# A change to a kernel

A Trainium2 kernel in raw Bass. Each change is traced through the code before it is run; then its result is given, and at the end why.

## The inputs

From the reference program:

~~~python
D_MODEL = 1024
BATCH = 1
SEQ = 1024
DEPTH = 1
N_HEADS = 8
HEAD_DIM = 64
V_HEAD_DIM = 2 * HEAD_DIM
ATTN_QK_WIDTH = 2 * N_HEADS * HEAD_DIM
ATTN_V_WIDTH = N_HEADS * V_HEAD_DIM
Q_BLOCK = 128
POOL_WINDOWS = (2, 4, 8, 16)
POOL_GROUPS = len(POOL_WINDOWS)
POOL_GROUP_DIM = 128
POOL_WIDTH = POOL_GROUPS * POOL_GROUP_DIM
N_BRANCHES = 2
IN_WIDTH = 2 * ATTN_QK_WIDTH + ATTN_V_WIDTH + POOL_WIDTH + N_BRANCHES * D_MODEL
PEER_HEADS = 8
PEER_KEYS = 128
PEER_EXPERTS = PEER_KEYS * PEER_KEYS
PEER_QUERY_DIM = 256
PEER_HALF = PEER_QUERY_DIM // 2
PEER_TOPK = 16
PEER_CHUNK = 128
DN_ALPHA = (2.0 * DEPTH) ** 0.25
DN_BETA = (8.0 * DEPTH) ** -0.25
LN_EPS = 1e-5
kernel_name = "hybrid_diffattn_pool_peer_deepnorm"
_drawn_inputs = setup_inputs
def setup_inputs(seed: int = 0) -> dict:
    key = jax.random.key(seed)
    ks = jax.random.split(key, 22)
    n = lambda k, shape, s: jax.random.normal(k, shape, jnp.float32) * s
    L, D = DEPTH, D_MODEL
    return {
        "x": n(ks[0], (BATCH, SEQ, D), 1.0),
        "w_in": n(ks[1], (L, D, IN_WIDTH), D ** -0.5),
        "b_gate": n(ks[2], (L, N_BRANCHES * D), 0.01),
        "lambda_q1": n(ks[3], (L, HEAD_DIM), 0.1),
        "lambda_k1": n(ks[4], (L, HEAD_DIM), 0.1),
        "lambda_q2": n(ks[5], (L, HEAD_DIM), 0.1),
        "lambda_k2": n(ks[6], (L, HEAD_DIM), 0.1),
        "subln_g": 1.0 + n(ks[7], (L, V_HEAD_DIM), 0.02),
        "w_attn_proj": n(ks[8], (L, ATTN_V_WIDTH, D), ATTN_V_WIDTH ** -0.5 * DN_BETA),
        "pool_w": n(ks[9], (L, POOL_GROUPS, POOL_GROUP_DIM, POOL_GROUP_DIM), POOL_GROUP_DIM ** -0.5),
        "pool_scale": 1.0 + n(ks[10], (L, POOL_WIDTH), 0.02),
        "w_pool_proj": n(ks[11], (L, POOL_WIDTH, D), POOL_WIDTH ** -0.5 * DN_BETA),
        "w_out": n(ks[12], (L, D, D), D ** -0.5 * DN_BETA),
        "ln1_g": 1.0 + n(ks[13], (L, D), 0.02),
        "ln1_b": n(ks[14], (L, D), 0.01),
        "peer_wq": n(ks[15], (L, D, PEER_HEADS * PEER_QUERY_DIM), D ** -0.5),
        "peer_subkeys": n(ks[16], (L, PEER_HEADS, 2, PEER_KEYS, PEER_HALF), PEER_HALF ** -0.5),
        "peer_u": n(ks[17], (L, PEER_EXPERTS, D), D ** -0.5),
        "peer_v": n(ks[18], (L, PEER_EXPERTS, D), DN_BETA),
        "ln2_g": 1.0 + n(ks[19], (L, D), 0.02),
        "ln2_b": n(ks[20], (L, D), 0.01),
    }
def setup_inputs(seed=0):
    import zlib
    import numpy as np
    out = dict(_drawn_inputs(seed))
    spreads = {}
    factors = {'b_gate': 7.396,
     'lambda_q1': 3.446,
     'lambda_k1': 2.922,
     'lambda_q2': 33.45,
     'subln_g': 4.057,
     'pool_scale': 3.931,
     'ln2_g': 8.029,
     'ln2_b': 16.718}
    for name, (base, spread) in spreads.items():
        noise = np.random.default_rng([zlib.crc32(name.encode()), seed]).standard_normal(out[name].shape)
        drawn = base * np.exp(spread * noise) if base else spread * noise
        out[name] = __import__('jax').numpy.asarray(drawn.astype(out[name].dtype))
    for name, factor in factors.items():
        out[name] = (out[name] * factor).astype(out[name].dtype)
    return out
~~~

## The kernel

This version passes the check below. Parts that the changes do not touch are left out, as marked.

~~~python
import itertools
from contextlib import ExitStack
import numpy as np
import concourse.bass as bass
from concourse import mybir
F32 = mybir.dt.float32
I32 = mybir.dt.int32
U32 = mybir.dt.uint32
ACT = mybir.ActivationFunctionType
ALU = mybir.AluOpType
AX = mybir.AxisListType
P = 128
T = 1024
D = 1024
TT = T // P
DC = D // P
HALF = 512
# ... lines 18 to 22 left out
RH = 8
NK = 128
TOPK = 16
ALPHA = 2.0 ** 0.25
# ... lines 27 to 34 left out
SLOTS = RH * TOPK
RING = 8
# ... lines 37 to 48 left out
LAST_SLOT = SLOTS * TT
GTS = (2, 3, 3)
NG = len(GTS)
# ... lines 52 to 128 left out
def chunks(g, k):
    keys = (tile_of(g, k) + 1) * P
    return [min(HALF, keys - begin) for begin in range(0, keys, HALF)]
TURNS = [0] + list(itertools.accumulate(len(chunks(g, k)) for g in range(NG) for k in range(NSTEPS[g])))
def turn_no(g, k, c):
    return TURNS[STEP0[g] + k] + c
def score_no(g, k, c, wh):
    return 2 * turn_no(g, k, c) + wh
def pool_steps(g, i):
    return (1 if g in (0, NG - 1) else 2) + (i + 1) + (2 if g == 0 else 0)
POOL_STEPS = [0] + list(itertools.accumulate(pool_steps(g, i) for g in range(NG) for i in range(NP)))
def merged(*streams):
    heads = [[next(stream, None), stream] for stream in streams]
    while True:
        live = [head for head in heads if head[0] is not None]
        if not live:
            return
        head = min(live, key=lambda item: item[0])
        yield head[0]
        head[0] = next(head[1], None)
def woven(stream):
    due = [next(stream, None)]
    def advance(slot):
        while due[0] is not None and due[0] <= slot:
            due[0] = next(stream, None)
    return advance
def all_stages(stage):
    return merged(*(stage(g) for g in range(NG)))
# ... lines 157 to 163 stand in the diff
DVE_SUMS = list(itertools.accumulate(1 if by_vector(t) else 0 for t in range(LAST_SLOT)))
BASED = [n for n in range(TT) if any(by_vector(t) for t in range(SLOTS * n, SLOTS * (n + 1)))]
class Place:
    def __init__(self, nc):
        self.nc = nc
    def __call__(self, name, kib, shape, dtype=F32):
        return self.nc.alloc_sbuf_tensor_at(name, shape, dtype, offset=int(BASE + kib * KB))
def turned_at(g, i):
    return unit_at(g, i) + (4, 3, 5)[g]
def score_chunk_at(g, k, c):
    return step_at(g, k) + SCORE_GAP[g] * c
def lent(slot):
    return slot >= 78 and 14 <= slot % SLOTS < 118
def values_lent(g, k):
    return g > 0 and lent(step_at(g, k) + DO_VALUES[g])
def output_lent(g, k):
    return g > 0 and lent(step_at(g, k) + DO_OT[g])
def scores_behind(g, k):
    at = step_at(g, k) + DO_OT[g]
    return sum(2 for j in range(NSTEPS[g]) for c in range(len(chunks(g, j))) if score_chunk_at(g, j, c) <= at) + score_no(
        g, 0, 0, 0)
def output_behind(g, k):
    at = [j for j in range(NSTEPS[g]) if not output_lent(g, j) and step_at(g, j) + DO_OT[g] < step_at(g, k)]
    return STEP0[g] + at[-1] + 1 if g and at else 0
def last_lent(n, is_lent, offset):
    uses = [STEP0[g] + k for g in range(1, NG) for k in range(NSTEPS[g])
            if is_lent(g, k) and (step_at(g, k) + offset[g]) // SLOTS == n]
# ... lines 191 to 195 left out
def build(nc, ctx, a, ident, k_scr, v_scr, b_scr, y_scr, s_scr, out):
    at = Place(nc)
# ... lines 198 to 203 left out
    bias = [at(f"bias{g}", (165, 38.5, 46.5)[g], [P, T]) for g in range(NG)]
# ... lines 205 to 208 left out
    aT = [[at(f"aT0{u}", 183 + u, [P, KTS[0] * P]) for u in range(2)],
          [at(f"aT1{c}", 50 + 2 * c, [P, (HALF, P)[c]]) for c in range(2)],
          [at(f"aT2{c}", 50.5 + 2 * c, [P, HALF]) for c in range(2)]]
# ... lines 212 to 223 left out
    wo = [[at(f"wo{g}{c}", (range(105, 137, 4), (0, 4, 8, 12, 16, 24, 28, 32), (12, 16, 30, 34, 38, 57.5, 61.5, 65.5))[g][c],
              [P, D]) for c in range(DC)] for g in range(NG)]
    xs = [at(f"xs{g}", (153, 36, 69.5)[g], [P, D]) for g in range(NG)]
    ytok = [at(f"ytok{u}", 181 + 4 * u, [P, D]) for u in range(2)]
    zn = [ytok, [ytok[0]] + [at(f"zn1{u}", 40 + 4 * u, [P, D]) for u in range(2)],
          [ytok[1]] + [at(f"zn2{u}", 77 + 4 * u, [P, D]) for u in range(2)]]
    gb1 = [at(f"gb1{g}", (189, 68, 0)[g], [P, 2, D]) for g in range(NG)]
    yT = [[at(f"yT{g}{half}", ((74, 78), (52.5, 95), (46.5, 24))[g][half], [P, DC // 2, WS[g]]) for half in range(2)]
          for g in range(NG)]
    wq = [[at(f"wq{g}{r}", ((82, 86), (48, 76), (8, 42))[g][r], [P, D]) for r in range(2)] for g in range(NG)]
    wq_early = [at(f"wq_early{r}", 65 + 4 * r, [P, D]) for r in range(2)]
# ... lines 235 to 240 left out
    lam_in = at("lam_in", 62, [P, 4, DH])
    lam_t = at("lam_t", 63, [P, 2, DH])
    st_a = at("st_a", 104, [P, 64])
    mx, nmx, den, ssq, rstd_a = st_a[:, 0:4], st_a[:, 4:6], st_a[:, 6:8], st_a[:, 21:23], st_a[:, 23:25]
    rden = [st_a[:, 32 + 2 * i:34 + 2 * i] for i in range(4)]
    ms, mhalf_a, neglam, o_gain, le, lexp, ratio = (st_a[:, 25:27], st_a[:, 13:14], st_a[:, 14:15], st_a[:, 15:16],
                                                 st_a[:, 16:18], st_a[:, 18:20], st_a[:, 20:21])
    tail = at("tail", 104.25, [P, PG, PAD])
    bg = at("bg", 104.5, [P, 2 * DC])
    psc = at("psc", 104.5625, [P, PG])
    count = at("count", 104.625, [P, PAD])
    icount = at("icount", 104.6875, [P, PAD], I32)
    st1 = at("st_c", 104.75, [P, 20])
    stats1, mv1, rstd1, nmr1, var1, mhalf1 = (st1[:, 0:12], st1[:, 12:14], st1[:, 14:15], st1[:, 15:16], st1[:, 16:17],
                                              st1[:, 17:18])
    ring = [at(f"ring{r}", 105 + 8 * r, [P, 2 * D]) for r in range(RING)]
    s = [at(f"s{i}", 169 + i, [P, 2, NK]) for i in range(SBUFS)]
    s2 = at("s2", 173, [P, 2, NK])
    cand = at("cand", 174, [P, CAND])
    cand2 = at("cand2", 175, [P, CAND])
    hot = at("hot", 175, [P, TOPK, TOPK])
    diag = [at(f"diag{i}", 176 + 0.5 * i, [P, P]) for i in range(DIAGS)]
    best = at("best", 178, [P, RH, TOPK])
    gate = at("gate", 178.5, [P, RH, TOPK])
    idx = at("idx", 179, [P, SLOTS], U32)
# ... lines 266 to 273 stand in the diff
    topf = at("topf", 205.25, [P, 2, TOPK])
    ab = at("ab", 205.375, [P, 2, TOPK], U32)
    abf = at("abf", 205.5, [P, 2, TOPK])
    rc = at("rc", 205.625, [P, 2, TOPK])
    besti = at("besti", 205.75, [P, TOPK], U32)
    i16 = at("i16", 205.8125, [P, TOPK])
    i16_raw = at("i16_raw", 205.875, [P, TOPK], I32)
    esum = at("esum", 206, [P, RH])
    st = at("st_e", 206.125, [P, 20])
    stats, mv, rstd, nmr, var, mhalf = (st[:, 0:12], st[:, 12:14], st[:, 14:15], st[:, 15:16], st[:, 16:17],
                                        st[:, 17:18])
    ps = [ctx.enter_context(nc.psum_tensor(f"w_ps{i}", [P, HALF], F32)) for i in range(4)]
    o_ps = [[ctx.enter_context(nc.psum_tensor(f"r_o{u}{half}", [P, HALF], F32)) for half in range(2)] for u in range(2)]
    def gate_at(g, j):
        if g == 0:
            return gates_0[:, j]
        part = (gates_1, gates_2)[g - 1]
        first = (4, 2)[g - 1]
        if j < first:
            return part[0][:, j]
        return part[1][:, j - first] if j < NGATE - 2 else part[2][:, j - NGATE + 2]
    def unit_bank(g, i):
        return ps[i % 2] if g == 0 else ps[0]
    def pool_bank(g, i):
        return ps[2 + i % 2] if g == 0 else ps[3]
    def score_bank(g, wh):
        return o_ps[0][wh] if g == 0 else ps[1 + wh]
    def turn_bank(g, k):
        return ps[2 + k % 2] if g == 0 else ps[3]
    def value_bank(g, k):
        if values_lent(g, k):
            return o_ps[((step_at(g, k) + DO_VALUES[g]) // SLOTS + 1) % 2][0]
        return o_ps[1][0] if g == 0 else ps[3]
    def out_bank(g, k):
        if output_lent(g, k):
            return o_ps[((step_at(g, k) + DO_OT[g]) // SLOTS + 1) % 2][1]
        return o_ps[1][1] if g == 0 else ps[2]
    def branch_bank(g, n, which):
        return o_ps[n % 2][which] if g == 0 else ps[2 * (n % 2) + which]
    def mix_bank(g, half):
        return o_ps[0][half] if g == 0 else ps[half]
    def flip_bank(g, half):
        return o_ps[1][half] if g == 0 else ps[2 + half]
    def query_bank(g):
        return o_ps[1][0] if g == 0 else ps[1]
    def compare_bank(g):
        return o_ps[1][1] if g == 0 else ps[2]
    def sem(name):
        return ctx.enter_context(nc.semaphore("r_" + name))
    consts, lam_loaded, lam_exp, lam_step, bias_made, bias_in, small_in, pw_in = (
        sem("consts"), sem("lam_loaded"), sem("lam_exp"), sem("lam_step"), sem("bias_made"),
        [sem(f"bias_in{g}") for g in range(NG)], sem("small_in"), [sem(f"pw_in{g}") for g in range(NG)])
    x_in, x_all_in = [sem(f"x_in{c}") for c in range(DC)], [sem(f"x_all_in{g}") for g in range(1, NG)]
    w_in = [[sem(f"w_in{g}{k}") for k in range(RAWS)] for g in range(NG)]
    unit, evac, v_turned, v_copied = sem("unit"), sem("evac"), sem("v_turned"), sem("v_copied")
    k_saved, v_saved, k_back, v_back = (
        [sem("k_saved0"), sem("k_saved1")], [sem("v_saved0"), sem("v_saved1")],
        [sem("k_back0"), sem("k_back1")], [sem("v_back0"), sem("v_back1")])
    s_ready, logit_done, bias_step, mx_ready, e_ready, mix_step, a_ready = (
        sem("s_ready"), sem("logit_done"), sem("bias_step"), sem("mx_ready"), sem("e_ready"), sem("mix_step"),
        sem("a_ready"))
    a_turned, aT_copied, o_done, o_copied, ssq_ready, root_step, rstd_a_ready, on_ready, on_turned, o_ready = (
        sem("a_turned"), sem("aT_copied"), sem("o_done"), sem("o_copied"), sem("ssq_ready"), sem("root_step"),
        sem("rstd_a_ready"), sem("on_ready"), sem("on_turned"), sem("o_ready"))
    p_step, p_done, pm_unit, pm_scaled = sem("p_step"), sem("p_done"), sem("pm_unit"), sem("pm_scaled")
    c0_in, c_in = [sem(f"c0_in{n}") for n in range(DC)], [sem("c_in0"), sem("c_in1")]
    c_unit, gated, merge_done = sem("c_unit"), sem("gated"), sem("merge_done")
    wo_in, gb1_in = [sem(f"wo_in{c}") for c in range(DC)], sem("gb1_in")
    xs_in, mixed, z1_ready = sem("xs_in"), sem("mixed"), sem("z1_ready")
    stat1, rstd1_ready, nmr1_ready, zn_ready, y1_scaled, y1_ready, y1_out, tr_ready, tr_copied = (
        sem("stat1"), sem("rstd1_ready"), sem("nmr1_ready"), sem("zn_ready"), sem("y1_scaled"), sem("y1_ready"),
        sem("y1_out"), sem("tr_ready"), sem("tr_copied"))
    k_in, wq_in, q_unit, q_copied, scored, s_copied, s_stored = (
        sem("k_in"), [sem("wq_in0"), sem("wq_in1")], sem("q_unit"), sem("q_copied"), sem("scored"), sem("s_copied"),
        [sem("s_stored0"), sem("s_stored1")])
    wq_early_in = [sem("wq_early_in0"), sem("wq_early_in1")]
    s_in, s_used = [sem(f"s_in{i}") for i in range(SBUFS)], sem("s_used")
    table = sem("table")
    step, exp_in, exp_out, inverted, gate_ready, idx_ready = (sem("step"), sem("exp_in"), sem("exp_out"),
                                                              sem("inverted"), sem("gate_ready"), sem("idx_ready"))
    diag_ready, summed, vsummed, joined = sem("diag_ready"), sem("summed"), sem("vsummed"), sem("joined")
    z_based, bg_halved, s_direct = sem("z_based"), sem("bg_halved"), sem("s_direct")
    row_in = [sem(f"row_in{r}") for r in range(RING)]
    dotted, gelu_out, coef_ready = sem("dotted"), sem("gelu_out"), sem("coef_ready")
# ... lines 358 to 364 stand in the diff
    def y_of(n):
        if n < T0S[2]:
            return ytok[n % 2]
        return zn[2][n - T0S[2]]
    def branch_weights(g, n):
        return wc[0][n] if g == 0 else wc[g][n % 2]
    def query_weights(g, hp):
        return wq_early[hp - 2] if g == 0 and hp in (2, 3) else wq[g][hp % 2]
    def query_count(g, hp):
        return 16 * (hp // 2 + (0 if hp >= 4 else 1)) if g == 0 else 16 * (HP // 2 * g + hp // 2)
    @block.sync
    def _(sp):
        def units(g):
            for i in range(UNITS):
                if i < RAWS:
                    yield (T_A[0] - 60 + (2 if i else 0), EARLY + 1, norm_at(1, GTS[1]) + 9)[g]
                    if g == NG - 1 and i == 0:
                        sp.wait_ge(mixed, 2 * KTS[g - 1])
                else:
                    yield unit_at(g, i - RAWS) + 3
                    sp.wait_ge(unit, UNITS * g + i - RAWS + 1)
                kind, j = SEQ[i]
                sp.dma_start(w_raw[g][i % RAWS][:], a["w_in"][FIRST_OF[kind] + j]).then_inc(w_in[g][i % RAWS], 16)
        def tokens(g):
            yield (T_A[0] - 59, EARLY, norm_at(1, GTS[1]) + 8)[g]
# ... lines 390 to 403 left out
            if g == 0:
                yield unit_at(0, 2)
                sp.wait_ge(bias_made, 2)
                sp.dma_start(b_scr, bias[0][:]).then_inc(bias_in[0], 16)
                sp.dma_start(gb[:, 0], a["ln2_g"].to_broadcast([P, D])).then_inc(gb_in, 16)
                sp.dma_start(gb[:, 1], a["ln2_b"].to_broadcast([P, D])).then_inc(gb_in, 16)
            else:
# ... lines 411 to 414 left out
                sp.dma_start(bias[g][:], b_scr).then_inc(bias_in[g], 16)
# ... lines 416 to 459 left out
        def rest(g):
# ... lines 461 to 490 left out
            for row, name in enumerate(("ln1_g", "ln1_b")):
                sp.dma_start(gb1[g][:, row], a[name].to_broadcast([P, D])).then_inc(gb1_in, 16)
# ... lines 493 to 517 left out
            rows = slice(T0S[g] + 1, KTS[g])
            for h in range(RH):
                yield score_at(g, h + 1) + 3
                sp.wait_ge(s_copied, HP * g + 2 * h + 2)
                sp.dma_start(s_scr[h, :, rows], s_out[g][h % 2][:]).then_inc(s_stored[h % 2], 16)
        def stage(g):
            parts = [units(g), tokens(g), rest(g), scoring(g)]
            if g < NG - 1:
                parts += [keys_out(g), scores_out(g)]
            if g:
                parts += [keys_back(g), values_back(g)]
            if g == 1:
                parts.append(first_norm_out())
            return merged(*parts)
        def search_in(k):
            n, h = k // RH, k % RH
            if n not in LOADED:
                return
            sp.wait_ge(s_used, k - SBUFS + 1)
            sp.wait_ge(s_stored[h % 2], 16 * (RH // 2 * (0 if n < KTS[0] else 1) + h // 2 + 1))
            sp.dma_start(s[k % SBUFS][:], s_scr[h, :, n]).then_inc(s_in[k % SBUFS], 16)
        def tokens_in(n):
            i = PARKED.index(n)
            sp.wait_ge(joined, 2 * n - 2)
            sp.wait_ge(y1_out, 16 * (i + 1))
# ... lines 543 to 549 stand in the diff
            n, k = slot // SLOTS, slot // TOPK
            advance(slot)
            if slot % TOPK == 6 and k + 3 < RH * TT:
                search_in(k + 3)
            if n + 1 in PARKED and slot % SLOTS == 20:
                tokens_in(n + 1)
# ... lines 556 to 562 stand in the diff
            nc.gpsimd.memset(pad[0][0][:, 0:PAD], 0.0).then_inc(consts, 1)
            nc.gpsimd.memset(ident[:], 0.0).then_inc(consts, 1)
            nc.gpsimd.iota(iota[:], [[1, T]], base=-(TT - 1) * P, channel_multiplier=-1).then_inc(consts, 1)
            nc.gpsimd.memset(mhalf_a, -0.5).then_inc(consts, 1)
            pool.wait_ge(consts, 4)
            nc.gpsimd.affine_select(out=ident[:], in_=ident[:], compare_op=ALU.not_equal, fill=1.0, base=0,
                                    pattern=[[-1, P]], channel_multiplier=1).then_inc(consts, 1)
            nc.gpsimd.tensor_copy(bias[0][:], iota[:]).then_inc(consts, 1)
            pool.wait_ge(consts, 6)
            nc.gpsimd.affine_select(out=bias[0][:], in_=bias[0][:], compare_op=ALU.is_ge, fill=MASK, base=(TT - 1) * P,
                                    pattern=[[-1, T]], channel_multiplier=1).then_inc(bias_made, 1)
            nc.gpsimd.iota(icount[:], [[1, PAD]], base=1, channel_multiplier=0).then_inc(consts, 1)
            nc.gpsimd.memset(mhalf1, -0.5).then_inc(consts, 1)
            nc.gpsimd.iota(i16_raw[:], [[1, TOPK]], base=0, channel_multiplier=0).then_inc(table, 1)
            nc.gpsimd.memset(mhalf, -0.5).then_inc(table, 1)
            pool.wait_ge(table, 2)
            nc.gpsimd.tensor_copy(i16[:], i16_raw[:]).then_inc(table, 1)
        def roots(g):
            for k in range(NSTEPS[g]):
                m = STEP0[g] + k
                yield step_at(g, k) + DO_ROOT[g]
                pool.wait_ge(ssq_ready, m + 1)
                own = slice(m % 2, m % 2 + 1)
                nc.gpsimd.tensor_scalar(ms[:, own], ssq[:, own], 1.0 / DV, EPS, ALU.mult, ALU.add).then_inc(root_step, 1)
                pool.wait_ge(root_step, m + 1)
                nc.gpsimd.tensor_tensor(rstd_a[:, own], ms[:, own], mhalf_a, ALU.pow).then_inc(rstd_a_ready, 1)
                pool.wait_ge(rstd_a_ready, m + 1)
                nc.gpsimd.tensor_scalar(osb_of(g, k)[:], osb_of(g, k)[:], rstd_a[:, own], None, ALU.mult).then_inc(on_ready, 1)
# ... lines 591 to 600 left out
        def root(n):
            pool.wait_ge(stat_step, 4 * n + 4)
            nc.gpsimd.tensor_tensor(rstd, var, mhalf, ALU.pow).then_inc(rstd_ready, 1)
# ... lines 604 to 606 left out
        for n in range(TT):
            for slot in range(SLOTS):
                t = SLOTS * n + slot
                if slot % TOPK == 0:
                    pool.wait_ge(idx_ready, t // TOPK + 1)
                if t >= RING:
                    if by_vector(t - RING):
                        pool.wait_ge(vsummed, DVE_SUMS[t - RING])
                    else:
                        pool.wait_ge(summed, PE_SUMS[t - RING])
                nc.gpsimd.indirect_dma_start(
                    out=ring[t % RING][:], out_offset=None, in_=a["uv"],
                    in_offset=bass.IndirectOffsetOnAxis(ap=idx[:, slot:slot + 1], axis=0)).then_inc(row_in[t % RING], 16)
                advance(t - RING)
                if n and slot == 20:
                    root(n - 1)
        root(TT - 1)
    @block.scalar
    def _(act):
        def evacuate(g, i):
# ... lines 627 to 646 left out
            else:
# ... lines 648 to 652 left out
                nc.scalar.activation(gate_at(g, j), bank, ACT.Tanh, bias=bg[:, j:j + 1], scale=0.5).then_inc(evac, 1)
# ... lines 654 to 673 left out
        def pooling(g):
            for i in range(NP):
                yield pooled_at(g, i) + 1
                act.wait_ge(pm_unit, NP * g + i + 1)
                nc.scalar.activation(pm[g][:, i], pool_bank(g, i)[:, 0:WS[g]], ACT.Copy,
                                     scale=psc[:, i:i + 1]).then_inc(pm_scaled, 1)
        def exponents(g):
            for k in range(NSTEPS[g]):
# ... lines 682 to 685 left out
                for wh in range(2):
                    nc.scalar.activation(e[g][k % 2][:, wh, 0:n], e[g][k % 2][:, wh, 0:n], ACT.Exp,
                                         bias=nmx[:, wh:wh + 1], accum_out=den[:, wh:wh + 1]).then_inc(e_ready, 1)
# ... lines 689 to 700 left out
        def transposed(g):
            for k in range(NSTEPS[g]):
# ... lines 703 to 710 left out
                nc.scalar.activation(o_all[g][:, h, j * P:(j + 1) * P], out_bank(g, k)[:, 0:P], ACT.Copy,
                                     scale=o_gain).then_inc(o_ready, 1)
# ... lines 713 to 721 left out
        def first_norms(g):
            for n in range(GTS[g]):
# ... lines 724 to 726 left out
                nc.scalar.activation(zn[g][n][:], zn[g][n][:], ACT.Identity, scale=rstd1,
                                     bias=nmr1).then_inc(zn_ready, 1)
# ... lines 729 to 752 left out
                    own = slice(p * NK, (p + 1) * NK)
                    if g < NG - 1:
                        if k >= SBUFS and p == 0:
                            act.wait_ge(s_used, k - SBUFS + 1)
                        nc.scalar.activation(s[k % SBUFS][:, p], bank[:, 0:NK], ACT.Copy).then_inc(s_direct, 1)
                        if h >= 2 and p == 0:
                            act.wait_ge(s_stored[h % 2], 16 * (RH // 2 * g + h // 2))
                        nc.scalar.activation(s_out[g][h % 2][:, :, own],
                                             bank[:, NK:GTS[g] * NK].rearrange("p (t n) -> p t n", t=GTS[g] - 1),
                                             ACT.Copy).then_inc(s_copied, 1)
                    else:
                        nc.scalar.activation(s_all[:, h, :, own],
                                             bank[:, 0:GTS[g] * NK].rearrange("p (t n) -> p t n", t=GTS[g]),
                                             ACT.Copy).then_inc(s_copied, 1)
        def stage(g):
            return merged(units(g), pooling(g), turned_out(g), transposed(g), exponents(g), head_norm(g), first_norms(g),
                          flipped(g), queries(g), scores_out(g))
        def exponent(g):
            h = g % RH
            act.wait_ge(exp_in, g + 1)
            nc.scalar.activation(gate[:, h, :], gate[:, h, :], ACT.Exp,
                                 accum_out=esum[:, h:h + 1]).then_inc(exp_out, 1)
        def shares():
            for g in range(1, RH * TT):
                yield exponent_at(g)
# ... lines 778 to 786 stand in the diff
            act.wait_ge(dotted, t + GROUP)
            if slot % TOPK == 0:
                act.wait_ge(gate_ready, t // TOPK + 1)
            nc.scalar.activation(gel[:, slot:slot + GROUP], dot[:, slot:slot + GROUP], ACT.Gelu).then_inc(gelu_out, 1)
            act.wait_ge(gelu_out, t // GROUP + 1)
            for j in range(GROUP):
                e_ = slot % TOPK + j
                nc.scalar.activation(coef[:, slot + j:slot + j + 1], gel[:, slot + j:slot + j + 1], ACT.Copy,
                                     scale=gate[:, h, e_:e_ + 1]).then_inc(coef_ready, 1)
            for j in range(GROUP):
                if by_vector(t + j):
                    continue
                u = PE_SUMS[t + j] - 1
                act.wait_ge(coef_ready, t + j + 1)
                if u >= DIAGS:
                    act.wait_ge(summed, u - DIAGS + 1)
                nc.scalar.activation(diag[u % DIAGS][:], ident[:], ACT.Copy,
                                     scale=coef[:, slot + j:slot + j + 1]).then_inc(diag_ready, 1)
        act.dma_start(bg[:], a["b_gate"]).then_inc(small_in, 16)
        act.dma_start(psc[:], a["pool_scale"]).then_inc(small_in, 16)
        for i in range(4):
            act.dma_start(lam_in[:, i, :], a[("lambda_q1", "lambda_k1", "lambda_q2", "lambda_k2")[i]].to_broadcast(
                [P, DH])).then_inc(lam_loaded, 16)
        act.dma_start(o_gain, a["subln"]).then_inc(lam_loaded, 16)
# ... lines 811 to 817 stand in the diff
        advance(-1)
        for n in range(TT):
            for slot in range(0, SLOTS, GROUP):
                coefficients(n, slot)
                if n and slot == 20:
                    normalize(n - 1)
                advance(SLOTS * n + slot + GROUP)
        normalize(TT - 1)
    @block.vector
    def _(dve):
        spread_i = i16[:].unsqueeze(1).to_broadcast([P, TOPK, TOPK])
        PER = 17
        def setup():
            dve.wait_ge(lam_loaded, 16 * 5)
            for i in range(2):
                nc.vector.tensor_tensor_reduce(lam_t[:, i, :], lam_in[:, 2 * i, :], lam_in[:, 2 * i + 1, :], 1.0, 0.0,
                                               ALU.mult, ALU.add, le[:, i:i + 1]).then_inc(lam_step, 1)
            nc.vector.tensor_scalar(o_gain, o_gain, 1.0 - LAM_INIT, None, ALU.mult).then_inc(lam_step, 1)
        def setup_2():
            dve.wait_ge(bias_made, 1)
            nc.vector.tensor_scalar(bias[0][:], bias[0][:], 1.0 / SCALE, None, ALU.mult).then_inc(bias_made, 1)
            dve.wait_ge(consts, 8)
            nc.vector.tensor_copy(count[:], icount[:]).then_inc(consts, 1)
            dve.wait_ge(consts, 9)
            nc.vector.reciprocal(count[:], count[:]).then_inc(consts, 1)
# ... lines 843 to 845 left out
            nc.vector.tensor_scalar(neglam, neglam, -LAM_INIT, None, ALU.add).then_inc(lam_step, 1)
            dve.wait_ge(lam_step, 5)
            dve.wait_ge(small_in, 32)
            nc.vector.tensor_scalar(bg[:], bg[:], 0.5, None, ALU.mult).then_inc(bg_halved, 1)
            dve.wait_ge(consts, 10)
        def pooling(g):
# ... lines 852 to 855 left out
            for i, window in enumerate(WINDOWS):
# ... lines 857 to 873 left out
                for level in range(i + 1):
# ... lines 875 to 879 left out
                    done = then(nc.vector.tensor_tensor(pad[g][dst][:, begin:], pad[g][src][:, begin:],
                                                        pad[g][src][:, begin - lag:PAD + WS[g] - lag], ALU.add))
# ... lines 882 to 886 left out
                if g == 0:
                    done = then(nc.vector.tensor_tensor(pad[g][dst][:, PAD:PAD + window], pad[g][src][:, PAD:PAD + window],
                                                        count[:, 0:window], ALU.mult))
# ... lines 890 to 895 left out
                nc.vector.scalar_tensor_tensor(pad[g][dst][:, begin:], pad[g][src][:, begin:], 1.0 / window,
                                               base[:, begin:], ALU.mult, ALU.subtract).then_inc(p_done, 1)
        def logits(g):
            for k in range(NSTEPS[g]):
# ... lines 900 to 904 left out
                for c, n in enumerate(sizes):
                    for wh in range(2):
                        i = score_no(g, k, c, wh)
                        yield step_at(g, k) + DO_LOGIT[g] + (SCORE_GAP[g] * c + wh if g else 0)
                        if c == wh == 0:
                            if k == 0:
                                dve.wait_ge(bias_in[g], 16)
                            if k % GTS[g] == 0:
                                if m:
                                    dve.wait_ge(logit_done, i)
                                nc.vector.tensor_scalar(bias[g][:], bias[g][:], 0.5, None,
                                                        ALU.mult).then_inc(bias_step, 1)
# ... lines 917 to 920 left out
                        begin = c * HALF + (TT - 1 - qt) * P
                        nc.vector.tensor_tensor_reduce(both[:, wh, c * HALF:c * HALF + n], score_bank(g, wh)[:, 0:n],
                                                       bias[g][:, begin:begin + n], SCALE, NEG, ALU.add, ALU.max,
# ... lines 924 to 932 left out
                nc.vector.tensor_scalar(ratio, rden[m % 4][:, 1:2], den[:, 0:1], neglam, ALU.mult,
                                        ALU.mult).then_inc(mix_step, 1)
# ... lines 935 to 939 left out
                nc.vector.scalar_tensor_tensor(p_a[g][k % 2][:, 0:n], both[:, 1, 0:n], ratio, both[:, 0, 0:n],
                                               ALU.mult, ALU.add).then_inc(a_ready, 1)
        def outputs(g):
            for k in range(NSTEPS[g]):
# ... lines 944 to 950 left out
                nc.vector.tensor_scalar(osb_of(g, k)[:], value_bank(g, k)[:, 0:DV], rden[m % 4][:, 0:1], None,
                                        ALU.mult).then_inc(o_copied, 1)
        def branches(g):
            for n in range(DC):
# ... lines 955 to 958 left out
                nc.vector.scalar_tensor_tensor(gate_at(g, n), gate_at(g, n), 1.0, branch_bank(g, n, 0)[:, 0:WS[g]],
                                               ALU.add, ALU.mult).then_inc(gated, 1)
                yield branch_at(g, n) + 11 * BRANCH_LEN[g] // 12 + 1
                dve.wait_ge(c_unit, 2 * c + 2)
                nc.vector.scalar_tensor_tensor(gate_at(g, n + DC), gate_at(g, n + DC), 1.0,
                                               branch_bank(g, n, 1)[:, 0:WS[g]], ALU.add, ALU.mult).then_inc(gated, 1)
                yield branch_at(g, n) + 11 * BRANCH_LEN[g] // 12 + 2
                dve.wait_ge(gated, 2 * c + 2)
                nc.vector.tensor_tensor(gate_at(g, n), gate_at(g, n), gate_at(g, n + DC), ALU.add).then_inc(merge_done, 1)
        def residuals(g):
            for n in range(GTS[g]):
                t = T0S[g] + n
                z1 = zn[g][n]
                for half in range(2):
                    cols = slice(half * HALF, (half + 1) * HALF)
# ... lines 974 to 977 left out
                    nc.vector.scalar_tensor_tensor(z1[:, cols], xs[g][:, cols], 2.0 * ALPHA, mix_bank(g, half)[:], ALU.mult,
                                                   ALU.add).then_inc(z1_ready, 1)
                for half in range(2):
                    yield norm_at(g, n + 1) + 3 + half
                    dve.wait_ge(z1_ready, 2 * t + half + 1)
                    nc.vector.bn_stats(stats1[:, 6 * half:6 * half + 6],
                                       z1[:, half * HALF:(half + 1) * HALF]).then_inc(stat1, 1)
# ... lines 985 to 992 left out
                nc.vector.tensor_scalar(var1, mv1[:, 1:2], 4.0 * EPS, None, ALU.add).then_inc(stat1, 1)
        def first_norms(g):
            for n in range(GTS[g]):
# ... lines 996 to 1001 left out
                nc.vector.tensor_scalar(nmr1, mv1[:, 0:1], rstd1, -1.0, ALU.mult, ALU.mult).then_inc(nmr1_ready, 1)
# ... lines 1003 to 1006 left out
                nc.vector.tensor_tensor(z1[:], z1[:], gb1[g][:, 0], ALU.mult).then_inc(y1_scaled, 1)
                yield norm_at(g, n + 1) + 11
                dve.wait_ge(y1_scaled, t + 1)
                nc.vector.tensor_tensor(z1[:], z1[:], gb1[g][:, 1], ALU.add).then_inc(y1_ready, 1)
# ... lines 1011 to 1023 left out
        def retrieve(g):
# ... lines 1025 to 1041 left out
            if g < RH * SAVED:
                dve.sem_inc(s_used, 1)
# ... lines 1044 to 1053 left out
            done = seal(nc.vector.tensor_tensor(cand[:].rearrange("p (a b) -> p a b", a=TOPK),
                                                top[:, 0, :].unsqueeze(2).to_broadcast([P, TOPK, TOPK]),
                                                top[:, 1, :].unsqueeze(1).to_broadcast([P, TOPK, TOPK]), ALU.add))
# ... lines 1057 to 1077 left out
            for half in range(2):
# ... lines 1079 to 1083 left out
                dve.wait_ge(step, done)
                done = seal(nc.vector.tensor_tensor(hot[:], hot[:],
                                                    topf[:, half].unsqueeze(1).to_broadcast([P, TOPK, TOPK]), ALU.mult))
                yield
                dve.wait_ge(step, done)
                done = seal(nc.vector.tensor_reduce(rc[:, half], hot[:], AX.X, ALU.add))
            assert done == PER * (g + 1)
            yield
            dve.wait_ge(step, done)
            if g >= RH:
                dve.wait_ge(summed, PE_SUMS[TOPK * (g - RH + 1) - 1])
            nc.vector.scalar_tensor_tensor(idx[:, TOPK * h:TOPK * (h + 1)], rc[:, 0], float(NK), rc[:, 1], ALU.mult,
                                           ALU.add).then_inc(idx_ready, 1)
            nc.vector.tensor_scalar(gate[:, h, :], best[:, h, :], best[:, h, 0:1], None,
                                    ALU.subtract).then_inc(exp_in, 1)
            yield
        def invert(g):
            h = g % RH
            dve.wait_ge(exp_out, g + 1)
            nc.vector.reciprocal(esum[:, h:h + 1], esum[:, h:h + 1]).then_inc(inverted, 1)
        def share(g):
            h = g % RH
            dve.wait_ge(inverted, g + 1)
            nc.vector.tensor_scalar(gate[:, h, :], gate[:, h, :], esum[:, h:h + 1], None,
                                    ALU.mult).then_inc(gate_ready, 1)
# ... lines 1109 to 1137 stand in the diff
        def variance(n):
            dve.wait_ge(stat_step, 4 * n + 3)
            nc.vector.tensor_scalar(var, mv[:, 1:2], EPS, None, ALU.add).then_inc(stat_step, 1)
        def shift(n):
# ... lines 1142 to 1152 stand in the diff
            if slot in (10, 11):
                spreads(n, slot - 10)
            if slot == 12:
                moments(n)
            if slot == 13:
                variance(n)
            if slot == 18:
                shift(n)
            if slot == 26:
                gain(n)
            if slot == 28:
                offset(n)
        def product(n, slot):
            t = SLOTS * n + slot
            r = t % RING
            dve.wait_ge(row_in[r], 16 * (t // RING + 1))
            nc.vector.tensor_tensor_reduce(ring[r][:, 0:D], ring[r][:, 0:D], y_of(n)[:], 1.0, 0.0, ALU.mult,
                                           ALU.add, dot[:, slot:slot + 1]).then_inc(dotted, 1)
        setup()
        advance = woven(all_stages(stage))
        advance(query_at(0, 2))
        dve.wait_ge(table, 3)
        for _ in retrieve(0):
            pass
        advance(-1)
        dve.wait_ge(gb_in, 32)
        invert(0)
        share(0)
        search = retrieve(1)
        for n in range(TT):
            if n in PARKED:
                dve.wait_ge(y_in[PARKED.index(n)], 16)
            else:
                dve.wait_ge(y1_ready, n + 1)
            for slot in range(SLOTS):
                product(n, slot)
# ... lines 1189 to 1195 stand in the diff
                    if j == 0:
                        search = retrieve(g)
                    for _ in range((LATE_STEPS if g == 1 else STEPS_AT)[j]):
                        next(search)
                if j == 5 and 2 <= g <= RH * TT:
                    invert(g - 1)
                if j == 6 and 2 <= g <= RH * TT:
                    share(g - 1)
                if n:
                    norm_step(n - 1, slot)
                advance(SLOTS * n + slot)
        for slot in range(SLOTS):
            norm_step(TT - 1, slot)
    @block.tensor
    def _(pe):
        def units(g):
            behind = 1 if g else 2
            for i in range(UNITS):
                u = UNITS * g + i
                yield unit_at(g, i)
                bank = unit_bank(g, i)[:, 0:WS[g]]
                if i == 0 and g:
                    pe.wait_ge(evac, u)
                if i == 0 and g == NG - 1:
# ... lines 1220 to 1256 left out
        def scores(g):
            for k in range(NSTEPS[g]):
                h = k // GTS[g]
                qs = slice(k % GTS[g] * P, (k % GTS[g] + 1) * P)
                for c, n in enumerate(chunks(g, k)):
# ... lines 1262 to 1275 left out
                    begin = c * HALF
# ... lines 1277 to 1280 left out
        def turns(g):
            for k in range(NSTEPS[g]):
                m = STEP0[g] + k
                for c, n in enumerate(chunks(g, k)):
# ... lines 1285 to 1294 left out
                    for b in range(n // P):
                        begin = c * HALF + b * P
# ... lines 1297 to 1299 left out
        def bank_free(slot):
            if slot < SLOTS:
                pe.wait_ge(s_copied, HP)
            else:
                pe.wait_ge(joined, 2 * (slot // SLOTS))
        def values(g):
            for k in range(NSTEPS[g]):
# ... lines 1307 to 1318 left out
                for b in range(blocks):
                    per = HALF // P
# ... lines 1321 to 1361 left out
        def mixes(g):
            for n in range(GTS[g]):
# ... lines 1364 to 1368 left out
                for half in range(2):
                    if n:
                        pe.wait_ge(z1_ready, 2 * (t - 1) + half + 1)
                    cols = slice(half * HALF, (half + 1) * HALF)
                    for c in range(DC):
# ... lines 1374 to 1376 left out
                        ins = nc.tensor.matmul(mix_bank(g, half)[:], gate_at(g, c)[:, n * P:(n + 1) * P], wo[g][c][:, cols],
# ... lines 1378 to 1425 left out
        def spread(n, slot):
            t = SLOTS * n + slot
# ... lines 1428 to 1431 left out
            if slot == 0 and n >= 2:
                pe.wait_ge(joined, 2 * (n - 2) + 2)
# ... lines 1434 to 1438 left out
            for half in range(2):
                ins = nc.tensor.matmul(o_ps[n % 2][half][:], diag[(u - 1) % DIAGS][:],
                                       ring[t % RING][:, D + half * HALF:D + (half + 1) * HALF],
                                       start=slot == 0, stop=slot == SLOTS - 1)
# ... lines 1443 to 1445 left out
        for n in range(TT):
            for slot in range(SLOTS):
                if not by_vector(SLOTS * n + slot):
                    spread(n, slot)
                advance(SLOTS * n + slot + PE_AHEAD)
def program(nc, a, out):
    at = Place(nc)
# ... lines 1453 to 1455 left out
    y_scr = nc.dram_tensor("y_scr", (len(PARKED), P, D), F32).ap()
# ... lines 1457 to 1461 left out
def kernel(**inputs):
# ... lines 1463 to 1467 left out
    arrays["x"] = one["x"].reshape(TT, P, D) if one["x"].ndim == 2 else one["x"]
# ... lines 1469 to 1472 left out
    arrays["wq"] = one["peer_wq"].reshape(DC, P, 2 * RH, P).transpose(2, 1, 0, 3).reshape(2 * RH, P, D)
# ... lines 1474 to 1484 left out
    out = nc.dram_tensor("out", (1, T, D), F32, kind="ExternalOutput").ap()
    program(nc, aps, out)
    return run_bass_kernel_spmd(nc, [arrays], core_ids=[0]).results[0]["out"]
~~~

## The check

Each version is built for the chip and then run in the instruction-level simulator with its race detector on. The run must end, and the outputs must be finite and agree with the reference within bounds. A version can fail by a data race, a semaphore race, a deadlock, NaN or inf, wrong values, a read of memory that it has not written, or a refusal by the build. The simulator fills memory that was never written with NaN and refuses most reads of bytes that still belong to an earlier tile.

## Change 1, to the kernel above

~~~diff
--- before.py
+++ after.py
@@ -157,7 +157,7 @@
 def final_pad(i):
     return 2 - i % 2
 def by_vector(t):
-    if not (24 if t >= SLOTS else 3) <= t % SLOTS < SLOTS - 4:
+    if not 3 <= t % SLOTS < SLOTS - 4:
         return False
     return t % 2 == 1 and t < score_at(NG - 1, RH)
 PE_SUMS = list(itertools.accumulate(0 if by_vector(t) else 1 for t in range(LAST_SLOT)))
@@ -266,8 +266,7 @@
     dot = at("dot", 179.5, [P, SLOTS])
     gel = at("gel", 180, [P, SLOTS])
     coef = at("coef", 180.5, [P, SLOTS])
-    z = at("z_e", 189, [P, D])
-    yn = at("yn_e", 193, [P, D])
+    z = [at(f"z_e{i}", 189 + 4 * i, [P, D]) for i in range(2)]
     gb = at("gb_e", 197, [P, 2, D])
     top = at("top", 205, [P, 2, TOPK])
     topi = at("topi", 205.125, [P, 2, TOPK], U32)
@@ -358,7 +357,7 @@
     gb_in, y_in = sem("gb_in"), [sem("y_in0"), sem("y_in1")]
     stat_step, rstd_ready, nmr_ready, yn_ready, scaled, ready, stored = (
         sem("stat_step"), sem("rstd_ready"), sem("nmr_ready"), sem("yn_ready"), sem("scaled"), sem("ready"),
-        sem("stored"))
+        [sem("stored0"), sem("stored1")])
     block = ctx.enter_context(nc.Block())
     def osb_of(g, k):
         return (osb_0, osb_1, osb_2)[k % OSB[g]]
@@ -543,7 +542,7 @@
             sp.dma_start(ytok[n % 2][:], y_scr[i]).then_inc(y_in[i], 16)
         def store(n):
             sp.wait_ge(ready, n + 1)
-            sp.dma_start(out[n], yn[:]).then_inc(stored, 16)
+            sp.dma_start(out[n], z[n % 2][:]).then_inc(stored[n % 2], 16)
         advance = woven(all_stages(stage))
         advance(-1)
         for slot in range(LAST_SLOT):
@@ -556,7 +555,8 @@
             if slot % SLOTS == 60 and n:
                 store(n - 1)
         store(TT - 1)
-        sp.wait_ge(stored, 16 * TT)
+        for half in range(2):
+            sp.wait_ge(stored[half], 16 * (TT // 2))
     @block.gpsimd
     def _(pool):
         def setup():
@@ -778,9 +778,7 @@
                 exponent(g)
         def normalize(n):
             act.wait_ge(nmr_ready, n + 1)
-            if n:
-                act.wait_ge(stored, 16 * n)
-            nc.scalar.activation(yn[:], z[:], ACT.Identity, scale=rstd, bias=nmr).then_inc(yn_ready, 1)
+            nc.scalar.activation(z[n % 2][:], z[n % 2][:], ACT.Identity, scale=rstd, bias=nmr).then_inc(yn_ready, 1)
         def coefficients(n, slot):
             t = SLOTS * n + slot
             h = slot // TOPK
@@ -811,7 +809,6 @@
         act.wait_ge(lam_step, 3)
         nc.scalar.activation(lexp, le, ACT.Exp).then_inc(lam_exp, 1)
         act.wait_ge(small_in, 32)
-        act.sem_inc(yn_ready, 1)
         advance = woven(merged(all_stages(stage), shares()))
         advance(-4)
         exponent(0)
@@ -1109,29 +1106,31 @@
         def join(n, half):
             if half == 0:
                 dve.wait_ge(summed, PE_SUMS[SLOTS * (n + 1) - 1])
-                dve.wait_ge(yn_ready, n + 1)
+                if n >= 2 and n not in BASED:
+                    dve.wait_ge(stored[n % 2], 16 * (n // 2))
             cols = slice(half * HALF, (half + 1) * HALF)
             if n in BASED:
                 dve.wait_ge(vsummed, DVE_SUMS[SLOTS * (n + 1) - 1])
-                nc.vector.tensor_tensor(z[:, cols], z[:, cols], o_ps[n % 2][half][:], ALU.add).then_inc(joined, 1)
+                nc.vector.tensor_tensor(z[n % 2][:, cols], z[n % 2][:, cols], o_ps[n % 2][half][:], ALU.add).then_inc(joined, 1)
                 return
-            nc.vector.scalar_tensor_tensor(z[:, cols], y_of(n)[:, cols], ALPHA, o_ps[n % 2][half][:], ALU.mult,
-                                           ALU.add).then_inc(joined, 1)
+            nc.vector.scalar_tensor_tensor(z[n % 2][:, cols], y_of(n)[:, cols], ALPHA, o_ps[n % 2][half][:],
+                                           ALU.mult, ALU.add).then_inc(joined, 1)
         def lay_base(n):
-            dve.wait_ge(yn_ready, n + 1)
-            nc.vector.tensor_scalar(z[:], y_of(n)[:], ALPHA, None, ALU.mult).then_inc(z_based, 1)
+            if n >= 2:
+                dve.wait_ge(stored[n % 2], 16 * (n // 2))
+            nc.vector.tensor_scalar(z[n % 2][:], y_of(n)[:], ALPHA, None, ALU.mult).then_inc(z_based, 1)
         def add_row(t):
             n, slot = t // SLOTS, t % SLOTS
             dve.wait_ge(coef_ready, t + 1)
             dve.wait_ge(z_based, BASED.index(n) + 1)
             if DVE_SUMS[t] > 1:
                 dve.wait_ge(vsummed, DVE_SUMS[t] - 1)
-            nc.vector.scalar_tensor_tensor(z[:], ring[t % RING][:, D:], coef[:, slot:slot + 1], z[:], ALU.mult,
-                                           ALU.add).then_inc(vsummed, 1)
+            nc.vector.scalar_tensor_tensor(z[n % 2][:], ring[t % RING][:, D:], coef[:, slot:slot + 1], z[n % 2][:],
+                                           ALU.mult, ALU.add).then_inc(vsummed, 1)
         def spreads(n, half):
             dve.wait_ge(joined, 2 * n + half + 1)
             nc.vector.bn_stats(stats[:, 6 * half:6 * half + 6],
-                               z[:, half * HALF:(half + 1) * HALF]).then_inc(stat_step, 1)
+                               z[n % 2][:, half * HALF:(half + 1) * HALF]).then_inc(stat_step, 1)
         def moments(n):
             dve.wait_ge(stat_step, 4 * n + 2)
             nc.vector.bn_aggr(mv, stats).then_inc(stat_step, 1)
@@ -1142,11 +1141,11 @@
             dve.wait_ge(rstd_ready, n + 1)
             nc.vector.tensor_scalar(nmr, mv[:, 0:1], rstd, -1.0, ALU.mult, ALU.mult).then_inc(nmr_ready, 1)
         def gain(n):
-            dve.wait_ge(yn_ready, n + 2)
-            nc.vector.tensor_tensor(yn[:], yn[:], gb[:, 0], ALU.mult).then_inc(scaled, 1)
+            dve.wait_ge(yn_ready, n + 1)
+            nc.vector.tensor_tensor(z[n % 2][:], z[n % 2][:], gb[:, 0], ALU.mult).then_inc(scaled, 1)
         def offset(n):
             dve.wait_ge(scaled, n + 1)
-            nc.vector.tensor_tensor(yn[:], yn[:], gb[:, 1], ALU.add).then_inc(ready, 1)
+            nc.vector.tensor_tensor(z[n % 2][:], z[n % 2][:], gb[:, 1], ALU.add).then_inc(ready, 1)
         def norm_step(n, slot):
             if slot in (8, 9):
                 join(n, slot - 8)
@@ -1189,7 +1188,7 @@
                 t = SLOTS * n + slot
                 if t >= 2 and by_vector(t - 2):
                     add_row(t - 2)
-                if slot == (22 if n else 0) and n in BASED:
+                if slot == 0 and n in BASED:
                     lay_base(n)
                 g, j = (t + SEARCH_AHEAD) // TOPK, (t + SEARCH_AHEAD) % TOPK
                 if g < RH * TT:
~~~

### Trace

1. Hunks in order.
 - `by_vector`: the lower bound falls from 24 to 3 for tiles 1 and up. This moves `PE_SUMS`, `DVE_SUMS` and possibly `BASED`.
 - `z`, `yn` become `z[0]` at 189 KiB and `z[1]` at 193 KiB.
 - `stored` becomes two semaphores.
 - `store(n)` reads `z[n % 2]`, and the final wait is per parity.
 - `normalize` works in place and loses its `stored` wait.
 - The initial `act.sem_inc(yn_ready, 1)` goes.
 - `join`, `lay_base`, `add_row`, `spreads`, `gain`, `offset` use `z[n % 2]`, with changed waits.
 - `lay_base` moves from slot 22 to slot 0 in tiles 1 and up.

2. Row split. In tile 1, t=128..130 go to PE, 131 (slot 3) to VectorE, 132 to PE. Slots 124..127 go to PE. Does the PE group still open and close? `start=slot == 0, stop=slot == SLOTS - 1` are both PE slots, so the bank is opened and closed as before. At DVE slot 0 or 1, `by_vector(t - 2)` asks about slots 126 and 127, both false. The first `add_row` of a tile is therefore at slot 5, after `lay_base` at slot 0.

3. Space. Each z is 1024 x 4 = 4096 bytes: 189..193 and 193..197 KiB, then `gb` at 197. The footprint is unchanged. `gb1[0]` sits at 189..197 too. Its readers are DVE's `first_norms(0)` for tiles 0 and 1. Does `lay_base(0)` clobber the gain that tile 1 still needs? `retrieve(0)` and `advance(-1)` precede it, with stage 0's norms, and the offset step waits on `y1_scaled`. For `z[1]`, the first write is `lay_base(1)` at tile 1 slot 0, and `dve.wait_ge(y1_ready, n + 1)` with n=1 demands 2, the end of the last read of `gb1[0][:, 1]`. Other buffers there, if any, lie in lines left out.

4. Reuse of z. Tile 2 at slot 0 waits `stored[0] >= 16 * 1`, which is store(0). Tile 3 waits `stored[1] >= 16`, store(1). Tile 7, if not based, waits in `join` for `stored[1] >= 48`: stores 1, 3, 5. The count n//2 is exactly the earlier tiles of that parity. Each store followed `ready`, which follows `offset`, `gain` and `normalize`, so every earlier access of that z is behind it. A tile in `BASED` skips the wait in `join` because `lay_base` made it.

5. Could two DMAs in flight meet one `stored` wait? store(2) needs `ready >= 3`, which lies behind tile 2's own wait for store(0). Hence at most one DMA per semaphore is in flight, and 16 means fully landed, as the Trainium skill's DMA page requires. The end waits for 16 * 4 on each parity: tiles 0,2,4,6 and 1,3,5,7.

6. Overlap of tiles. In tile 1, DVE runs `lay_base(1)` at slot 0, `add_row` for slots 3 and 5 at slots 5 and 7 into `z[1]`, then `join(0)` at slots 8 and 9 on `z[0]`. `join(0)` waits `vsummed >= DVE_SUMS[127]`. Tile 1's increments come later in the count, and each `add_row` waits for the one before, so the value cannot be reached by the wrong increment. At slot 9 `add_row` of slot 7 comes before the second half of the join, again on the other z.

7. Same-engine hazards, since the VectorE page warns that its drain does not protect a read after write. `lay_base` to `add_row`: `z_based >= BASED.index(n) + 1`. `add_row` to `add_row`: `vsummed`. To `join`: `vsummed`. `join` to `spreads`: `joined >= 2n + half + 1`. `gain` to `offset`: `scaled`. Each edge has its semaphore.

8. In-place `normalize(0)` writes `z[0]`. Are the `bn_stats` reads finished? `moments` waits `stat_step >= 2`, then variance, root and shift follow to `nmr_ready`, so they are. `gain` waits `yn_ready >= 1`; with the initial increment removed, normalize(0) supplies exactly that. An unseen user of the old count would lie in omitted lines.

9. The removed `yn_ready` wait in `join` also protected the single `rstd` and `nmr`. Can root(1) overwrite `rstd` while normalize(0) reads it? root(1) needs `stat_step >= 8`, set by variance(1) at DVE tile 2 slot 13. DVE has by then passed `gain(0)` at tile 1 slot 26, which waited for normalize(0). shift(1), at tile 2 slot 18, is behind the same wait. The protection survives through `gain`.

10. Token lifetime. `lay_base(3)` now reads `ytok[1]` at slot 0. The loop head first waits `y_in` for parked tiles or `y1_ready` otherwise, so the bytes are present. `tokens_in` for tile 3 waits `joined >= 4`, after tile 1's products and base.

11. Deadlock by the early wait: at tile 2 slot 0 DVE waits store(0), which sync issues at tile 1 slot 60 after `ready >= 1`, from DVE tile 1 slot 28. All of this is behind DVE's position, and sync's printed calls up to slot 60 ask nothing of tile 2.

12. Deadlock around slot 18. shift(0) waits for pool's root(0), issued after gather slot 20. Gather 19 needs vector row 11, added at DVE slot 13. Gather 20 needs PE row 12, whose coefficient needs dots of its group, near slot 13. Neither requires DVE beyond 18. Act's normalize comes after group 20, which holds or precedes what add_row needs up to slot 23. `gain` at 26 is later. `GROUP` is not printed, but tile 0 uses the same two-slot delay from slot 3.

13. Ring and lent banks. Gather slot 9 waits for PE row 1, so PE waiting in `bank_free` for `joined` at DVE slot 9 meets the same requirement as before. Diag reuse waits four PE rows back: for slot 5 or earlier these are the previous tile's rows. For gather slot 11, `vsummed` of row 3 comes from DVE slot 5.

14. `idx` and `gate` reuse. Row 15 of tiles 1 and up in `BASED` is now a vector row, and `summed` with `PE_SUMS` covers only slot 14. The gather of slot 15 read `idx`: is it finished? DVE's `product` waited its `row_in` about a tile earlier, and `add_row` waited `coef_ready`, closing the read of `gate` too.

15. Weighing: no missing edge appears in printed lines. The riskiest new access is `lay_base(n)` writing `z[n % 2]` at slot 0 while the preceding tile is unfinished. It is closed by `dve.wait_ge(stored[n % 2], 16 * (n // 2))` and by the other parity. The residual risk is in the omitted stage waits and placements. The forecast is a pass.

Verdict before the run: it passes the check (chance of passing: 86 in 100).

### Result

The version passed the check.

## Why change 1 passed

A near version failed with a semaphore race:

~~~text
SemaphoreRace: DVE (I-20670) waits for semaphore $248 r_stored >= 96, which can be met by SP (I-1021) (incremented it to 96) and also by SP (I-1023) (incremented it to 112): on hardware the wait may pass after either.
~~~

From that version to this one:

~~~diff
--- before.py
+++ after.py
@@ -358,5 +358,5 @@
     stat_step, rstd_ready, nmr_ready, yn_ready, scaled, ready, stored = (
         sem("stat_step"), sem("rstd_ready"), sem("nmr_ready"), sem("yn_ready"), sem("scaled"), sem("ready"),
-        sem("stored"))
+        [sem("stored0"), sem("stored1")])
     block = ctx.enter_context(nc.Block())
     def osb_of(g, k):
@@ -543,5 +543,5 @@
         def store(n):
             sp.wait_ge(ready, n + 1)
-            sp.dma_start(out[n], z[n % 2][:]).then_inc(stored, 16)
+            sp.dma_start(out[n], z[n % 2][:]).then_inc(stored[n % 2], 16)
         advance = woven(all_stages(stage))
         advance(-1)
@@ -556,5 +556,6 @@
                 store(n - 1)
         store(TT - 1)
-        sp.wait_ge(stored, 16 * TT)
+        for half in range(2):
+            sp.wait_ge(stored[half], 16 * (TT // 2))
     @block.gpsimd
     def _(pool):
@@ -1107,5 +1108,5 @@
                 dve.wait_ge(summed, PE_SUMS[SLOTS * (n + 1) - 1])
                 if n >= 2 and n not in BASED:
-                    dve.wait_ge(stored, 16 * (n - 1))
+                    dve.wait_ge(stored[n % 2], 16 * (n // 2))
             cols = slice(half * HALF, (half + 1) * HALF)
             if n in BASED:
@@ -1117,5 +1118,5 @@
         def lay_base(n):
             if n >= 2:
-                dve.wait_ge(stored, 16 * (n - 1))
+                dve.wait_ge(stored[n % 2], 16 * (n // 2))
             nc.vector.tensor_scalar(z[n % 2][:], y_of(n)[:], ALPHA, None, ALU.mult).then_inc(z_based, 1)
         def add_row(t):
~~~

The weakest place is the reuse of `z[n % 2]` by a tile that lays no base. There the wait sits in `join(n, 0)`, which DVE reaches one tile late, after `offset(n - 1)` has raised `ready` to n. `store(n - 1)` may then be in flight.

In the near version 96 = 16 * (n - 1) gives n = 7. `ready` is already 7 when `join(7, 0)` is reached, so SP may have issued both store(5), which makes 96, and store(6), which makes 112, on one `stored`. Those are the two SP increments of the message. The blamed wait is likely the one in `join`: `lay_base(7)` would run at slot 0 of tile 7, before slot 28 lets store(6) go, so that wait would have only one candidate.

With `.then_inc(stored[n % 2], 16)` tile 7 waits for `stored[1] >= 48`, filled by stores 1, 3 and 5. Store(6) counts on `stored[0]`, and store(7) needs `ready >= 8`, which lies behind this join. The rule comes from the message; the Trainium skill's DMA page gives the chip's side: two DMAs in flight on one semaphore can fill a count before the earlier one has landed. The near version on a chip: not run.

The trace in hindsight. The forecast was right. Step 5 decided it: one store in flight per semaphore, because each store of a parity lies behind the wait for the one before it. Step 4 counted tile 7 correctly, 16 * 3 = 48 from stores 1, 3 and 5. The trace did not consider what a single shared `stored` would do at `join(7, 0)`. Step 3 rested on left-out lines for where stage 0's norms fall, and for tile 1 not being in `PARKED`; step 12 rested on the unprinted `GROUP`. The pass settles these doubts for the simulator only.

To carry over. When one buffer becomes two that alternate, check for each reuse wait whether the other buffer's DMA can already be in flight on the same semaphore. Look hardest where the wait comes later than usual, as in `join` for a tile without `lay_base`.
